# A change to a kernel

A Trainium2 kernel in Tile. Each change is traced through the code before it is run; then its result is given, and at the end why.

## The inputs

From the reference program:

~~~python
D_MODEL = 1024
BATCH = 1
SEQ = 512
DEPTH = 2
CHUNK = 64
N_MIXERS = 2
GLA_HEADS = 4
GLA_DK = D_MODEL // 2
GLA_DV = D_MODEL
GLA_DK_HEAD = GLA_DK // GLA_HEADS
GLA_DV_HEAD = GLA_DV // GLA_HEADS
GLA_GATE_RANK = 16
GLA_GATE_TAU = 16.0
GLA_IN_WIDTH = 2 * GLA_DK + 2 * GLA_DV + GLA_GATE_RANK
ATT_HEADS = 16
ATT_HEAD_DIM = D_MODEL // ATT_HEADS
LEFT_CHUNKS = 8
BAND = (LEFT_CHUNKS + 1) * CHUNK
MAX_REL = 128
N_REL = 2 * MAX_REL + 1
D_FF = 4 * D_MODEL
DEEPNORM_ALPHA = (2.0 * DEPTH) ** 0.25
DEEPNORM_BETA = (8.0 * DEPTH) ** -0.25
LN_EPS = 1e-5
RMS_EPS = 1e-6
NEG_INF = -1e30
N_GLA_LAYERS = (DEPTH + 1) // 2
N_ATT_LAYERS = DEPTH // 2
kernel_name = "hybrid_gla_chunkattn_deepnorm_adaln"
_drawn_inputs = setup_inputs
def setup_inputs(seed: int = 0) -> dict:
    key = jax.random.key(seed)
    ks = jax.random.split(key, 16)
    nrm = lambda k, shape, s: jax.random.normal(k, shape, jnp.float32) * s
    D = D_MODEL
    return {
        "x": nrm(ks[0], (BATCH, SEQ, D), 1.0),
        "c": nrm(ks[1], (BATCH, D), 1.0),
        "w_ada": nrm(ks[2], (DEPTH, D, 6 * D), 0.1 * D ** -0.5),
        "b_ada": nrm(ks[3], (DEPTH, 6 * D), 0.02),
        "ln_g": 1.0 + nrm(ks[4], (DEPTH, 2, D), 0.02),
        "ln_b": nrm(ks[5], (DEPTH, 2, D), 0.02),
        "gla_w_in": nrm(ks[6], (N_GLA_LAYERS, D, GLA_IN_WIDTH), D ** -0.5),
        "gla_w_gk2": nrm(ks[7], (N_GLA_LAYERS, GLA_GATE_RANK, GLA_DK), GLA_GATE_RANK ** -0.5),
        "gla_b_gk": nrm(ks[8], (N_GLA_LAYERS, GLA_DK), 0.1),
        "gla_g_norm": 1.0 + nrm(ks[9], (N_GLA_LAYERS, GLA_HEADS, GLA_DV_HEAD), 0.02),
        "gla_w_out": nrm(ks[10], (N_GLA_LAYERS, GLA_DV, D), DEEPNORM_BETA * GLA_DV ** -0.5),
        "att_w_in": nrm(ks[11], (N_ATT_LAYERS, D, 3 * D), D ** -0.5),
        "att_b_in": nrm(ks[12], (N_ATT_LAYERS, 3 * D), 0.02),
        "att_rel_bias": nrm(ks[13], (N_ATT_LAYERS, ATT_HEADS, N_REL), 0.2),
        "att_w_out": nrm(ks[14], (N_ATT_LAYERS, D, D), DEEPNORM_BETA * D ** -0.5),
        "ff_w1": nrm(jax.random.fold_in(ks[15], 0), (DEPTH, D, D_FF), D ** -0.5),
        "ff_w2": nrm(jax.random.fold_in(ks[15], 1), (DEPTH, D_FF, D), DEEPNORM_BETA * D_FF ** -0.5),
    }
def setup_inputs(seed=0):
    import zlib
    import numpy as np
    out = dict(_drawn_inputs(seed))
    spreads = {}
    factors = {'gla_b_gk': 6.713, 'gla_g_norm': 8.0, 'att_b_in': 7.867, 'att_rel_bias': 7.52}
    for name, (base, spread) in spreads.items():
        noise = np.random.default_rng([zlib.crc32(name.encode()), seed]).standard_normal(out[name].shape)
        drawn = base * np.exp(spread * noise) if base else spread * noise
        out[name] = __import__('jax').numpy.asarray(drawn.astype(out[name].dtype))
    for name, factor in factors.items():
        out[name] = (out[name] * factor).astype(out[name].dtype)
    return out
~~~

## The kernel

This version passes the check below. Parts that the changes do not touch are left out, as marked.

~~~python
from contextlib import ExitStack
import concourse.bass as bass
import concourse.tile as tile
import concourse.bass_isa as bass_isa
from concourse import mybir
from concourse.masks import make_identity
from concourse._compat import with_exitstack
F32 = mybir.dt.float32
F32R = mybir.dt.float32r
U32 = mybir.dt.uint32
AF = mybir.ActivationFunctionType
ALU = mybir.AluOpType
AX = mybir.AxisListType
P = 128
D = 1024
S = 512
KT = D // P
HT = S // 2
ALPHA = 4.0 ** 0.25
LN_EPS = 1e-5
RMS_EPS = 1e-6
NEG = -1e30
TAU = 16.0
C_ADA = 0
C_LNG = 96
C_LNB = 128
C_BGK = 160
C_GN = 164
C_BQ = 172
C_BK = 180
N_COL = 188
SH1, SC1, G1, SH2, SC2, G2 = range(6)
class InOrder:
    def __init__(self, tc, eng):
        self.tc, self.eng, self.prev = tc, eng, None
    def __getattr__(self, name):
        f = getattr(self.eng, name)
        def g(*a, **k):
            r = f(*a, **k)
            i = getattr(r, "ins", None)
            if i is not None:
                if self.prev is not None:
                    self.tc.add_manual_dep(i, self.prev.name,
                                           mybir.DependencyInfo(mybir.DependencyClass.NoSync, mybir.DependencyReason.DATA),
                                           reason="order")
                self.prev = i
            return r
        return g
@with_exitstack
def trunk(ctx, tc, xT, c, ada, cols, gk1, gk2, w_qk, w_v, w_g, w_go, a_qk, a_v, a_bv, a_tab,
          a_win, a_o, f1, f2, out):
    nc = tc.nc
    V, A, G, T = (InOrder(tc, e) for e in (nc.vector, nc.scalar, nc.gpsimd, nc.tensor))
    const = ctx.enter_context(tc.tile_pool(name="const", bufs=1))
    xpool = ctx.enter_context(tc.tile_pool(name="xpool", bufs=1))
    act = ctx.enter_context(tc.tile_pool(name="act", bufs=26))
    rawp = ctx.enter_context(tc.tile_pool(name="rawp", bufs=5))
    wp = ctx.enter_context(tc.tile_pool(name="wp", bufs=4))
    psp = ctx.enter_context(tc.tile_pool(name="psp", bufs=8, space=bass.MemoryType.PSUM))
    uid = [0]
    def nm(s):
        uid[0] += 1
        return f"{s}{uid[0]}"
    def bank():
        return psp.tile([P, S], F32, tag="ps", name=nm("ps"))
    def act_r():
        return act.tile([P, 2, S], F32R, tag="act", name=nm("ar"))
    def act_f():
        return act.tile([P, 2, S], F32, tag="act", name=nm("af"))
    def tt(eng, o, a, b, op):
        eng.tensor_tensor(out=o, in0=a, in1=b, op=op)
    def stt(o, a, s, b, op0, op1):
        V.scalar_tensor_tensor(out=o, in0=a, scalar=s, in1=b, op0=op0, op1=op1)
    def lo_of(eng, o, x, hi):
        return eng.tensor_tensor(out=o, in0=x, in1=hi.bitcast(F32), op=ALU.subtract)
    def mm3(ps, lhs, rhs, start, stop):
        T.matmul(ps, lhs[0], rhs[0], start=start, stop=False)
        T.matmul(ps, lhs[0], rhs[1], start=False, stop=False)
        T.matmul(ps, lhs[1], rhs[0], start=False, stop=stop)
    def tab_ln():
        A.preload_act_table_set("natural_log_exp_and_others")
    col = const.tile([P, N_COL], F32, name="col")
    csil = act.tile([P, D], F32, tag="act", name="csil")
    nc.sync.dma_start(out=csil, in_=c.to_broadcast([P, D]))
    A.activation(out=csil, in_=csil, func=AF.Silu)
    tab_ln()
    xs = [xpool.tile([P, S], F32, name=f"x{k}") for k in range(KT)]
    mods = const.tile([P, 2, 48], F32, name="mods")
    bq8 = const.tile([P, 8], F32, name="bq8")
    eps_rms = const.tile([P, 1], F32, name="eps_rms")
    ident = const.tile([P, P], F32, name="ident")
    ones_c = const.tile([P, P], F32, name="ones_c")
    ones_h = const.tile([P, P], F32, name="ones_h")
    def ada_unit(l, t, k):
        raw = rawp.tile([P, D], F32, tag="raw", name=nm("raw"))
        nc.sync.dma_start(out=raw, in_=ada[l, t * 8 + k])
        if (l, t, k) == (0, SH1, 0):
            nc.sync.dma_start(out=col, in_=cols)
            for ll in range(2):
                for ty in (SC1, G1, SC2, G2):
                    b = C_ADA + ll * 48 + ty * 8
                    G.tensor_scalar(out=col[:, b:b + 8], in0=col[:, b:b + 8], scalar1=1.0, scalar2=None, op0=ALU.add)
            G.tensor_scalar(out=bq8, in0=col[:, C_BQ:C_BQ + 8], scalar1=0.125, scalar2=None, op0=ALU.mult)
        if t == SC1 and l == 0:
            nc.sync.dma_start(out=xs[k], in_=xT[k * P:(k + 1) * P, :])
        i = t * 8 + k
        V.scalar_tensor_tensor(out=raw, in0=raw, scalar=1.0, in1=csil, op0=ALU.mult, op1=ALU.mult,
                               accum_out=mods[:, l, i:i + 1])
        tt(V, mods[:, l, i:i + 1], mods[:, l, i:i + 1], col[:, C_ADA + l * 48 + i:C_ADA + l * 48 + i + 1], ALU.add)
    def mod(l, t, k):
        return mods[:, l, t * 8 + k:t * 8 + k + 1]
    plan = []
    state = {"pos": 0, "look": 0}
    ready_w, ready_f = [], []
    def emit_unit():
        kind, what = plan[state["pos"]]
        state["pos"] += 1
        if kind == "a":
            ada_unit(*what)
            return
        raw = rawp.tile([P, D], F32, tag="raw", name=nm("raw"))
        nc.sync.dma_start(out=raw, in_=what)
        if kind in "ef":
            hi = act.tile([P, D], F32R, tag="act", name=nm("fhi"))
            lo = act.tile([P, D], F32R, tag="act", name=nm("flo"))
        else:
            hi = wp.tile([P, D], F32R, tag="whi", name=nm("whi"))
            lo = wp.tile([P, D], F32R, tag="wlo", name=nm("wlo"))
        if kind == "s":
            for q in range(2):
                A.copy(out=hi[:, q * S:(q + 1) * S], in_=raw[:, q * S:(q + 1) * S])
        else:
            A.copy(out=hi, in_=raw)
        lo_of(G if kind in "ps" else V, lo, raw, hi)
        (ready_f if kind == "f" else ready_w).append((hi, lo))
    def fill(n=None):
        n = state["look"] if n is None else n
        while len(ready_w) < n and state["pos"] < len(plan):
            emit_unit()
    later = []
    def next_w(f=True):
        for _ in range(2):
            if later:
                later.pop(0)()
        fill(1)
        r = ready_w.pop(0)
        if f:
            fill()
        return r
    def add_units(units, adas=(), per=1, kind="w"):
        adas = list(adas)
        for u in units:
            plan.append((kind, u))
            for _ in range(per):
                if adas:
                    plan.append(("a", adas.pop(0)))
        for a in adas:
            plan.append(("a", a))
    def add_out(units, fgs, adas=(), early=False, pool=0):
        adas = list(adas)
        for i, u in enumerate(units):
            if fgs and early and i > 3:
                plan.append(("f", fgs[i - 4]))
            plan.append(("e" if early and i < 4 else "p" if i < pool else "w", u))
            if fgs and not early and 1 < i < 6:
                plan.append(("f", fgs[i - 2]))
            if adas and i < 4:
                plan.append(("a", adas.pop(0)))
        for a in adas:
            plan.append(("a", a))
    def ada_list(l, *ts):
        return [(l, t, k) for t in ts for k in range(8)]
    for k in range(KT):
        plan.append(("a", (0, SH1, k)))
        plan.append(("a", (0, SC1, k)))
        plan.append(("s", w_qk[k]))
    add_units([w_v[k] for k in range(8)], ada_list(0, G1))
    add_units([w_g[k] for k in range(8)], ada_list(0, SC2, SH2), 2, kind="p")
    fg1 = lambda l: [f1[l, m] for m in range(4)]
    add_out([w_go[k] for k in range(8)], fg1(0), pool=2)
    def add_mlp(l, fgs, ad):
        ad = list(ad)
        for m in range(4, 8):
            plan.append(("w", f1[l, m]))
            plan.extend(("a", x) for x in ad[m - 4:m - 3])
        rest = [u for g in range(3) for u in [f2[l, g * 8 + m] for m in range(8)] + [f1[l, g * 8 + 8 + m] for m in range(8)]]
        add_units(rest, ad[4:])
        add_out([f2[l, 24 + m] for m in range(8)], fgs)
    add_mlp(0, [a_qk[0], a_qk[8], a_qk[1], a_qk[9]], ada_list(0, G2) + ada_list(1, SH1, SC1, G1, SC2, SH2, G2))
    add_units([a_v[k] for k in range(8)])
    for p in range(2, 8):
        add_units([a_qk[p], a_qk[8 + p]])
    add_out([a_o[k] for k in range(8)], fg1(1), early=True)
    add_mlp(1, [], [])
    def wk(w, k, n=P):
        return w[0][:, k * n:(k + 1) * n], w[1][:, k * n:(k + 1) * n]
    def uk(u, k, lo=0, hi=S):
        return u[k][:, 0, lo:hi], u[k][:, 1, lo:hi]
    def mtile(u, f=True):
        w = next_w(f)
        ps = bank()
        for k in range(KT):
            mm3(ps, wk(w, k), uk(u, k), k == 0, k == KT - 1)
        return ps
    def ln_cols(l, i, nxt):
# ... lines 206 to 209 left out
        if nxt is not None:
# ... lines 211 to 213 left out
            a1 = const.tile([P, 8], F32, name=nm("a1"))
            b1 = const.tile([P, 8], F32, name=nm("b1"))
            tt(G, a1, g, mS, ALU.mult)
            tt(G, b1, b, mS, ALU.mult)
            tt(G, b1, b1, mH, ALU.add)
            ag = const.tile([P, 8], F32, name=nm("ag"))
            ab = const.tile([P, 8], F32, name=nm("ab"))
            G.tensor_scalar(out=ag, in0=g, scalar1=ALPHA, scalar2=None, op0=ALU.mult)
            G.tensor_scalar(out=ab, in0=b, scalar1=ALPHA, scalar2=None, op0=ALU.mult)
            r.update(a=a1, b1=b1, ag=ag, ab=ab)
        return r
    cur = {}
    def boundary(src, l, gt, open_lnt, mk_cols, fg_evac, events=None, final=False):
        lnc = mk_cols()
        acc = act_f()
        accz, accq = acc[:, 0, :], acc[:, 1, :]
        shs = act_f()
        shift = shs[:, 0, :]
        nsq = [0]
        def sq_of(x, n):
            q = shs[:, 1, 0:n]
            if n < S:
                nsq[0] += 1
                q = shs[:, 1, (nsq[0] % 2) * HT:(nsq[0] % 2 + 1) * HT]
            A.activation(out=q, in_=x, func=AF.Square)
            return q
        pss, wts, left = {}, {}, {}
        def part(m, ks):
            if m not in pss:
                wts[m] = next_w(False)
                pss[m] = bank()
                left[m] = KT
            for k in ks:
                mm3(pss[m], wk(wts[m], k), uk(src, k), left[m] == KT, left[m] == 1)
                left[m] -= 1
        def ev(m):
            stt(xs[m], pss[m], mod(l, gt, m), xs[m], ALU.mult, ALU.add)
            if m == 1:
                tt(V, accz, xs[0], xs[1], ALU.add)
        def shift_mm():
            pm = bank()
            T.matmul(pm, ones_h, accz, start=True, stop=True)
            A.copy(out=shift, in_=pm)
            for j in (4, 5, 6, 7):
                tt(G, xs[j], xs[j], shift, ALU.subtract)
            for j in (0, 1):
                tt(V, xs[j], xs[j], shift, ALU.subtract)
        for e in (events or [(0, range(8)), (1, range(8)), (2, range(8)), "shift", (3, range(8))]):
            if e == "shift":
                shift_mm()
                continue
            if callable(e):
                e()
                continue
            part(*e)
            m = e[0]
            if left[m] == 0:
                ev(m)
                if m < 3:
                    fill(3)
        lnt = open_lnt()
        fill(4)
        ws = [next_w(False) for _ in range(4)]
        for m in (2, 3):
            tt(V, xs[m], xs[m], shift, ALU.subtract)
        tt(V, accz, xs[0], xs[1], ALU.add)
        A.activation(out=accq, in_=xs[0], func=AF.Square)
        tt(G, accq, accq, sq_of(xs[1], S), ALU.add)
        for m in (2, 3):
            tt(V, accz, accz, xs[m], ALU.add)
            tt(G, accq, accq, sq_of(xs[m], S), ALU.add)
        def half_mm(m, hf, ps, j):
            o = ps[:, j * HT:(j + 1) * HT]
            for k in range(KT):
                mm3(o, wk(ws[m - 4], k), uk(src, k, hf * HT, (hf + 1) * HT), k == 0, k == KT - 1)
        def half_ev(m, hf, ps, j):
            hs = slice(hf * HT, (hf + 1) * HT)
            xh = xs[m][:, hs]
            stt(xh, ps[:, j * HT:(j + 1) * HT], mod(l, gt, m), xh, ALU.mult, ALU.add)
            q = sq_of(xh, HT)
            tt(V, accz[:, hs], accz[:, hs], xh, ALU.add)
            tt(V if m == 7 or (final and hf and m > 5) else G, accq[:, hs], accq[:, hs], q, ALU.add)
        st = {}
        def tl(tag, bufs=2):
            return lnt.tile([P, HT], F32, tag=tag, bufs=bufs, name=nm(tag))
        def stats1(hf):
            hs = slice(hf * HT, (hf + 1) * HT)
            ps = bank()
            dm = ps[:, 0:HT]
            qm = ps[:, HT:S]
            T.matmul(dm, ones_c, accz[:, hs], start=True, stop=True)
            T.matmul(qm, ones_c, accq[:, hs], start=True, stop=True)
            d2 = tl("d2")
            A.activation(out=d2, in_=dm, func=AF.Square)
            mn = tl("mn", 1)
            A.copy(out=mn, in_=dm)
            tt(V, xs[0][:, hs], xs[0][:, hs], dm, ALU.subtract)
            ve = tl("ve", 1)
            stt(ve, qm, LN_EPS, d2, ALU.add, ALU.subtract)
            for k in (1, 3, 5, 7):
                tt(G, xs[k][:, hs], xs[k][:, hs], mn, ALU.subtract)
            ln = tl("d2")
            A.activation(out=ln, in_=ve, func=AF.Ln)
            y0 = tl("y0", 1)
            A.activation(out=y0, in_=ln, func=AF.Exp, scale=-0.5)
            for k in (2, 4):
                tt(V, xs[k][:, hs], xs[k][:, hs], dm, ALU.subtract)
            st[hf] = dm, ve, y0
        def stats2(hf):
            hs = slice(hf * HT, (hf + 1) * HT)
            dm, ve, y0 = st[hf]
            t = tl("d2")
            tt(V, t, y0, y0, ALU.mult)
            tt(V, xs[6][:, hs], xs[6][:, hs], dm, ALU.subtract)
            stt(t, t, -0.5, ve, ALU.mult, ALU.mult)
            y = tl("y")
            stt(y, t, 1.5, y0, ALU.add, ALU.mult)
            st[hf] = y
            for k in (1, 3, 5, 7):
                tt(G, xs[k][:, hs], xs[k][:, hs], y, ALU.mult)
        un = None if final else [act_r() for _ in range(KT)]
        us = {}
        def ap1(hf, p):
            ks = (2 * p, 2 * p + 1)
            hs = slice(hf * HT, (hf + 1) * HT)
            k = ks[0]
            tt(V, xs[k][:, hs], xs[k][:, hs], st[hf], ALU.mult)
            for k in ks:
                xh = xs[k][:, hs]
                a1, b1 = lnc["a"][:, k:k + 1], lnc["b1"][:, k:k + 1]
                us[k] = tl("u", 4)
                A.activation(out=un[k][:, 0, hs], in_=xh, func=AF.Identity, scale=a1, bias=b1)
                if k % 2:
                    V.tensor_scalar(out=us[k], in0=xh, scalar1=a1, scalar2=b1, op0=ALU.mult, op1=ALU.add)
                else:
                    A.activation(out=us[k], in_=xh, func=AF.Identity, scale=a1, bias=b1)
        def ap2(hf, p):
            hs = slice(hf * HT, (hf + 1) * HT)
            for k in (2 * p, 2 * p + 1):
                lo_of(V, un[k][:, 1, hs], us[k], un[k][:, 0, hs])
        def out_tile(hf, k, dve):
            hs = slice(hf * HT, (hf + 1) * HT)
            g, b = lnc["g"][:, k:k + 1], lnc["b"][:, k:k + 1]
            if k % 2 == 0:
                tt(V, xs[k][:, hs], xs[k][:, hs], st[hf], ALU.mult)
            o = tl("u", 4)
            if dve:
                V.tensor_scalar(out=o, in0=xs[k][:, hs], scalar1=g, scalar2=b, op0=ALU.mult, op1=ALU.add)
            else:
                A.activation(out=o, in_=xs[k][:, hs], func=AF.Identity, scale=g, bias=b)
            nc.sync.dma_start(out=out[k * P:(k + 1) * P, hs], in_=o)
        pa = {}
        for m in range(4, 8):
            pa[m] = bank()
            half_mm(m, 0, pa[m], 0)
            half_ev(m, 0, pa[m], 0)
        pb = {m: bank() for m in range(4, 8)}
        half_mm(4, 1, pb[4], 0)
        stats1(0)
        stats2(0)
        half_ev(4, 1, pb[4], 0)
        half_mm(5, 1, pb[5], 0)
        if final:
            order = (0, 1, 2, 4, 3, 6, 5, 7)
            for m in (5, 6, 7):
                if m > 5:
# ... lines 380 to 399 left out
        half_ev(7, 1, pb[7], 0)
        fw = [ready_f.pop(0) for _ in range(4)]
        def fg(hf, pf, ks):
            for k in ks:
                for i in range(4):
                    mm3(pf[i // 2][:, (i % 2) * HT:(i % 2 + 1) * HT], wk(fw[i], k), uk(un, k, hf * HT, (hf + 1) * HT),
                        k == 0 and i % 2 == 0, k == KT - 1 and i % 2 == 1)
        fa = [bank(), bank()]
        fg(0, fa, (0, 1))
# ... lines 409 to 421 left out
        for hf, pf in ((0, fa), (1, fb)):
            fill(1 + hf)
            rest = None
            for i in range(4):
                nxt = fg_evac(i, pf[i // 2][:, (i % 2) * HT:(i % 2 + 1) * HT], hf * HT, (hf + 1) * HT, True)
                if rest:
                    rest()
                rest = nxt
            rest()
        for k in range(KT):
            later.append(lambda k=k: A.activation(out=xs[k], in_=xs[k], func=AF.Identity, scale=lnc["ag"][:, k:k + 1],
                                                  bias=lnc["ab"][:, k:k + 1]))
        return un
    def gla():
        es = ExitStack()
        gc = es.enter_context(tc.tile_pool(name="gc", bufs=1))
        gt = es.enter_context(tc.tile_pool(name="gt", bufs=2))
        gk2_sb = gc.tile([48, S], F32, name="gk2_sb")
        gk_raw = gc.tile([P, KT, 16], F32, name="gk_raw")
        gk_sb = gc.tile([48, S], F32, name="gk_sb")
        rmask = gc.tile([P, S], F32, name="rmask")
        sel = gc.tile([P, S], F32, name="sel")
        at = [gc.tile([P, S], F32, name=f"at{i}") for i in range(2)]
        u = [act_r() for _ in range(KT)]
        pss = [bank() for _ in range(8)]
        for k in range(KT):
            w = next_w()
            A.activation(out=u[k][:, 0, :], in_=xs[k], func=AF.Identity, scale=mod(0, SC1, k), bias=mod(0, SH1, k))
            uf = gt.tile([P, S], F32, tag="t1", name=nm("uf"))
            V.tensor_scalar(out=uf, in0=xs[k], scalar1=mod(0, SC1, k), scalar2=mod(0, SH1, k), op0=ALU.mult, op1=ALU.add)
            lo_of(V, u[k][:, 1, :], uf, u[k][:, 0, :])
            for m in range(8):
# ... lines 454 to 458 left out
            if k == 1:
# ... lines 460 to 463 left out
                gk_t = wp.tile([P, D], F32R, tag="whi", name="gk_w")
# ... lines 465 to 491 left out
        A.copy(out=gk_sb, in_=pg[0:48, :])
# ... lines 493 to 497 left out
        def prep(h):
# ... lines 499 to 501 left out
            e = gt.tile([P, S], F32, tag="t1", name=nm("e"))
            A.activation(out=e, in_=pz, func=AF.Abs, bias=bcol)
            L = gt.tile([P, S], F32, tag="t2", name=nm("L"))
# ... lines 505 to 508 left out
            cum = gt.tile([P, 4, P], F32, tag="t3", name=nm("cum"))
            cumf = cum.rearrange("p b t -> p (b t)")
            V.tensor_tensor_scan(out=cumf, data0=rmask, data1=L, initial=0.0, op0=ALU.mult, op1=ALU.add)
            M = gt.tile([P, 4, P], F32, tag="t2", name=nm("M"))
            Mf = M.rearrange("p b t -> p (b t)")
            tt(V, M, cum, cum[:, :, 63:64].to_broadcast([P, 4, P]), ALU.subtract)
            dd = gc.tile([P, 3], F32, name=nm("dec"))
            tt(V, dd, M[:, 0:3, 127:128].rearrange("p a b -> p (a b)"),
               cum[:, 1:4, 63:64].rearrange("p a b -> p (a b)"), ALU.add)
            e1 = gt.tile([P, S], F32, tag="t1", name=nm("e1"))
            e2 = gt.tile([P, S], F32, tag="t3", name=nm("e2"))
# ... lines 520 to 530 left out
        def s1(h):
# ... lines 532 to 547 left out
            kt = gt.tile([P, 3 * P], F32, tag="kt", bufs=2, name=nm("kt"))
# ... lines 549 to 568 left out
        def s3a(h):
# ... lines 570 to 572 left out
            for d in range(2):
# ... lines 574 to 580 left out
                s = gt.tile([P, S], F32, tag="t1", name=nm("s"))
# ... lines 582 to 584 left out
            sqa = gt.tile([P, S], F32, tag="t3", name=nm("sqa"))
            tt(V, sqa, sq[0], sq[1], ALU.add)
            sqs[h] = sqa
        def s3b(h):
            ofs[h] = act_f()
            for d in range(2):
                c0 = C_GN + h * 2 + d
                stt(ofs[h][:, d, :], pos_[h][d], col[:, c0:c0 + 1], ys[h], ALU.mult, ALU.mult)
        o, ys, ofs = [], {}, {}
        def s4a(h):
            pm = bank()
            T.matmul(pm, ones_h, sqs[h], start=True, stop=True)
            y0 = gt.tile([P, S], F32, tag="y0", name=nm("y0"))
            A.activation(out=y0, in_=pm, func=AF.Ln, bias=eps_rms)
            A.activation(out=y0, in_=y0, func=AF.Exp, scale=-0.5)
            ve = gt.tile([P, S], F32, tag="t2", name=nm("ve"))
            V.tensor_scalar(out=ve, in0=pm, scalar1=RMS_EPS, scalar2=None, op0=ALU.add)
            t = gt.tile([P, S], F32, tag="t1", name=nm("t"))
            tt(V, t, y0, y0, ALU.mult)
            stt(t, t, -0.5, ve, ALU.mult, ALU.mult)
            stt(y0, t, 1.5, y0, ALU.add, ALU.mult)
            ys[h] = y0
        def s4b(h):
            rr = [act_r(), act_r()]
            for d in range(2):
                tt(V, sgs[h][:, d, :], sgs[h][:, d, :], ofs[h][:, d, :], ALU.mult)
                A.copy(out=rr[d][:, 0, :], in_=sgs[h][:, d, :])
            for d in range(2):
                lo_of(V, rr[d][:, 1, :], sgs[h][:, d, :], rr[d][:, 0, :])
            o.extend(rr)
        gps = {}
        def gmm(m):
            if m % 2 == 0:
                sgs[m // 2] = act_f()
            gps[m] = mtile(u, m < 6)
        def silu(m):
            A.activation(out=sgs[m // 2][:, m % 2, :], in_=gps[m], func=AF.Silu)
        def vpass(n, hooks):
            pv = [bank() for _ in range(4)]
# ... lines 624 to 630 left out
            for i in range(4):
                if i % 2:
                    V.tensor_copy(v[i][:, n, :], pv[i])
                else:
                    A.copy(out=v[i][:, n, :], in_=pv[i])
        nop = lambda: None
        vpass(0, [lambda: prep(0), lambda: prep(1), nop, nop])
        vpass(1, [lambda: prep(2), lambda: prep(3), lambda: s1(0), lambda: s1(1)])
        seq = {0: [lambda: silu(0), lambda: s2(0)],
               1: [lambda: silu(1), lambda: s3a(0), lambda: s2(1)],
               2: [lambda: silu(2), lambda: s1(2), lambda: s3a(1)],
               3: [lambda: silu(3), lambda: s2(2), lambda: s1(3), tab_ln, lambda: s4a(0), lambda: s4a(1), lambda: s3b(0), lambda: s3b(1)],
               4: [lambda: silu(4), lambda: s2(3), lambda: s3a(2), lambda: s4b(0)],
               5: [lambda: silu(5), lambda: s3a(3), lambda: s4b(1)],
               6: [tab_ln, lambda: s4a(2), lambda: s3b(2), lambda: s4a(3), lambda: fill(3), lambda: s4b(2), lambda: s3b(3), lambda: silu(6)],
               7: [lambda: silu(7), lambda: s4b(3), tab_ln]}
        for m in range(8):
            gmm(m)
            for f in seq[m]:
                f()
        ev = [(0, range(4)), (1, range(4)), (0, (4, 5)), (1, (4, 5)), (0, (6, 7)), (1, (6, 7)), (2, range(8)), (3, range(4)), "shift", (3, range(4, 8))]
        return o, ev, es
    qs, ks = [None] * 8, [None] * 8
    def hi_lo(t, f, h0, h1):
        A.copy(out=t[:, 0, h0:h1], in_=f[:, h0:h1])
        lo_of(V, t[:, 1, h0:h1], f[:, h0:h1], t[:, 0, h0:h1])
    def evac_qk(p, is_k, ps, h0, h1, split=False):
        lst = ks if is_k else qs
        if lst[p] is None:
            lst[p] = act_r()
        t = lst[p]
        f = cur["tmp"].tile([P, S], F32, tag="h32", bufs=2, name=nm("f"))
        if is_k:
            b, sc = col[:, C_BK + p:C_BK + p + 1], 1.0
        else:
            b, sc = bq8[:, p:p + 1], 0.125
        A.activation(out=f[:, h0:h1], in_=ps, func=AF.Identity, scale=sc, bias=b)
        if split:
            return lambda: hi_lo(t, f, h0, h1)
        hi_lo(t, f, h0, h1)
    def att(u):
        es = ExitStack()
        ac = es.enter_context(tc.tile_pool(name="ac", bufs=1))
        ab_ = es.enter_context(tc.tile_pool(name="ab", bufs=2))
        cur["tmp"] = ab_
        vt = [ac.tile([P, 8, 192], F32, name=f"vt{i}") for i in range(4)]
        for i in range(4):
            G.memset(vt[i][:, :, 64:128], 1.0)
        tab_c = ac.tile([P, 16], F32, name="tab_c")
        nc.sync.dma_start(out=tab_c, in_=a_tab.to_broadcast([P, 16]))
        ng = ac.tile([P, 16], F32, name="ng")
        G.tensor_scalar(out=ng, in0=tab_c, scalar1=-1.0, scalar2=None, op0=ALU.mult)
        sab = {}
        def s_pre(h):
            sA, sB = act_f(), act_f()
            b = sB[:, 0, 256:S]
            nc.sync.dma_start(out=b, in_=a_win[h])
            G.memset(b[64:128, 0:64], NEG)
            sab[h] = sA, sB, b
        W = [S, 384, 256, P]
        st, mbs, sps = {}, {}, {}
        def s_mm(h):
            p, r0 = h // 2, (h % 2) * 64
            rows = slice(r0, r0 + 64)
            q, k = qs[p], ks[p]
            pss = [bank()[:, 0:S], bank()[:, 0:384]]
            pl = bank()
            pss += [pl[:, 0:256], pl[:, 256:S]]
            for j in range(4):
                ps = pss[j]
                n = max(W[j], 256)
                mm3(ps[:, 0:n], (k[rows, 0, j * P:(j + 1) * P], k[rows, 1, j * P:(j + 1) * P]),
                    (q[rows, 0, S - n:S], q[rows, 1, S - n:S]), True, True)
            sps[h] = pss
        def s_a(h):
            sA, sB, b = sab[h]
            sAf = sA.rearrange("p a b -> p (a b)")
            s = [sAf[:, 0:S], sAf[:, S:S + 384], sB[:, 0, 0:256], sAf[:, S + 384:2 * S]]
            for j in range(4):
                ps = sps[h][j]
                off = max(W[j], 256) - W[j]
                nb = min(W[j], 256)
                stt(s[j][:, 0:nb], ps[:, off:off + nb], ng[:, h:h + 1], b[:, 0:nb], ALU.add, ALU.add)
                if W[j] > 256:
                    A.copy(out=s[j][:, 256:W[j]], in_=ps[:, 256:W[j]])
            mx = sB[:, 1, :]
            V.tensor_copy(mx[:, 0:P], s[0][:, 0:P])
            tt(V, mx[:, P:S], s[0][:, P:S], s[1], ALU.max)
            tt(V, mx[:, 256:S], mx[:, 256:S], s[2], ALU.max)
            tt(V, mx[:, 384:S], mx[:, 384:S], s[3], ALU.max)
            mb = ab_.tile([P, S], F32, tag="mb", name=nm("mb"))
            G.partition_all_reduce(mb, mx, P, bass_isa.ReduceOp.max)
            tt(G, s[0], s[0], mb, ALU.subtract)
            st[h] = (s, sAf)
            mbs[h] = mb
        def s_b(h):
            s_b1(h)
            s_b2(h)
        def s_b1(h):
            s, sAf = st[h]
            mb = mbs[h]
            tt(V, s[1], s[1], mb[:, P:S], ALU.subtract)
            tt(V, s[2], s[2], mb[:, 256:S], ALU.subtract)
            tt(V, s[3], s[3], mb[:, 384:S], ALU.subtract)
        def s_b2(h):
            s, sAf = st[h]
            A.activation(out=sAf, in_=sAf, func=AF.Exp)
            A.activation(out=s[2], in_=s[2], func=AF.Exp)
        def pv(h):
            p = h // 2
            c0 = (h % 2) * 64
            ps = bank()
            s = st[h][0]
            for j in range(4):
                T.matmul(ps[:, j * P:S], vt[j][:, p, c0:c0 + P], s[j], start=(j == 0), stop=(j == 3))
            return ps
        o = []
        fin = {}
        def fin1(p, pa, pb):
            s = ab_.tile([P, S], F32, tag="h32", name=nm("s"))
            A.copy(out=s[0:64, :], in_=pa[64:128, :])
            A.copy(out=s[64:128, :], in_=pb[0:64, :])
            y = ab_.tile([P, S], F32, tag="mb", name=nm("y"))
            A.activation(out=y, in_=s, func=AF.Ln)
            A.activation(out=y, in_=y, func=AF.Exp, scale=-1.0)
            fin[p] = s, y, pa, pb
        def fin2(p):
            s, y, pa, pb = fin[p]
            tt(V, s, s, y, ALU.mult)
            V.tensor_scalar(out=s, in0=s, scalar1=-1.0, scalar2=2.0, op0=ALU.mult, op1=ALU.add)
            tt(V, y, y, s, ALU.mult)
            tt(V, s[0:64, :], pa[0:64, :], y[0:64, :], ALU.mult)
            tt(V, s[64:128, :], pb[64:128, :], y[64:128, :], ALU.mult)
        def fin3(p):
            s = fin[p][0]
            r = act_r()
            A.copy(out=r[:, 0, :], in_=s)
            lo_of(V, r[:, 1, :], s, r[:, 0, :])
            o.append(r)
        def finish(p, pa, pb):
            fin1(p, pa, pb)
            fin2(p)
            fin3(p)
        bv = act_f()
        nc.sync.dma_start(out=bv.rearrange("p a b -> p (a b)"), in_=a_bv.to_broadcast([P, D]))
        def vpass(n, hooks):
# ... lines 777 to 784 left out
            for i in range(4):
                ov = vt[i][:, n * 4:(n + 1) * 4, :].rearrange("p a (b c) -> p a b c", c=64)[:, :, 0:3:2, :]
                tt(V, ov, pvb[i].rearrange("p (a b c) -> p a b c", b=2, c=64),
                   bv[:, n, :].rearrange("p (a b c) -> p a b c", b=2, c=64), ALU.add)
        def both(*fs):
            def f():
                for x in fs:
                    x()
            return f
        nop = lambda: None
        s_pre(0)
        s_pre(1)
        vpass(0, [nop, nop, lambda: s_mm(0), lambda: s_a(0)])
        vpass(1, [lambda: s_mm(1), both(lambda: s_b(0), lambda: s_a(1)), nop, nop])
        prev = None
        for p in range(6):
            pq = mtile(u, False)
            s_pre(2 * p + 2)
            s_pre(2 * p + 3)
            if prev:
                fin1(*prev)
                fin2(p - 1)
            s_b1(2 * p + 1)
            s_mm(2 * p + 2)
            evac_qk(p + 2, 0, pq, 0, S)
            if prev:
                fin3(p - 1)
            s_a(2 * p + 2)
            s_b2(2 * p + 1)
            if p < 5:
                fill(2)
            pk = mtile(u, False)
            s_mm(2 * p + 3)
            evac_qk(p + 2, 1, pk, 0, S)
            s_a(2 * p + 3)
            s_b1(2 * p + 2)
            s_b2(2 * p + 2)
            fill(2)
            prev = (p, pv(2 * p), pv(2 * p + 1))
        s_pre(14)
        s_pre(15)
        hold = {}
        def e_pv(h):
            def f():
                hold[h] = pv(h)
            return f
        def t1():
            s_mm(14)
            fin1(*prev)
            fin2(5)
            s_b1(13)
            s_a(14)
            fin3(5)
            s_b2(13)
            fill(3)
        def t2():
            s_mm(15)
            s_b1(14)
            s_a(15)
            s_b2(14)
        ev = [t1, (0, range(5)), t2, e_pv(12), e_pv(13), lambda: fill(3), lambda: fin1(6, hold[12], hold[13]), lambda: fin2(6),
              lambda: fin3(6), lambda: s_b(15), (1, range(6)), (0, (5,)), (2, range(6)),
              e_pv(14), e_pv(15), lambda: finish(7, hold[14], hold[15]), lambda: fill(2), (3, range(7)),
              (0, (6, 7)), (1, (6, 7)), (2, (6, 7)), (3, (7,)), "shift"]
        return o, ev, es
    def mlp_fns():
        hs = []
        def evac_h(i, ps, h0, h1, split=False):
            if i == len(hs):
                hs.append(act_r())
            h = hs[i]
            f = cur["tmp"].tile([P, S], F32, tag="h32", bufs=2, name=nm("h32"))
            r = cur["tmp"].tile([P, S], F32, tag="r32", bufs=2, name=nm("r32"))
            A.activation(out=r[:, h0:h1], in_=ps, func=AF.Relu)
            tt(V, f[:, h0:h1], r[:, h0:h1], r[:, h0:h1], ALU.mult)
            if split:
                return lambda: hi_lo(h, f, h0, h1)
            hi_lo(h, f, h0, h1)
        def run(u, l):
            for g in range(4):
                for m in range(8):
                    if g or m >= 4:
                        evac_h(g * 8 + m, mtile(u), 0, S)
                cur = hs[g * 8:g * 8 + 8]
                if g < 3:
                    for m in range(8):
                        ps = mtile(cur)
                        stt(xs[m], ps, mod(l, G2, m), xs[m], ALU.mult, ALU.add)
            return hs[24:]
        return evac_h, run
    def opener(es, n):
        def f():
            if es is not None:
                es.close()
            e = ExitStack()
            cur["es"] = e
            cur["tmp"] = e.enter_context(tc.tile_pool(name=f"lnt{n}", bufs=1))
            return cur["tmp"]
        return f
    def same():
        return cur["tmp"]
    o, ev, es = gla()
    evac_h, run = mlp_fns()
    u = boundary(o, 0, G1, opener(es, 0), lambda: ln_cols(0, 0, (0, SH2, SC2)), evac_h, ev)
    hs = run(u, 0)
    u = boundary(hs, 0, G2, same, lambda: ln_cols(0, 1, (1, SH1, SC1)),
                 lambda i, ps, h0, h1, split: evac_qk(i // 2, i % 2, ps, h0, h1, split))
    cur["es"].close()
    o, ev, es = att(u)
    evac_h, run = mlp_fns()
    u = boundary(o, 1, G1, opener(es, 1), lambda: ln_cols(1, 0, (1, SH2, SC2)), evac_h, ev)
    hs = run(u, 1)
    boundary(hs, 1, G2, same, lambda: ln_cols(1, 1, None), None, final=True)
    cur["es"].close()
def kernel(**inputs):
    import numpy as np
    import concourse.bacc as bacc
    from concourse.bass_utils import run_bass_kernel_spmd
    a = {k: np.asarray(v) for k, v in inputs.items()}
    cont = np.ascontiguousarray
    def mt(w):
        k, m = w.shape
        return w.reshape(k // (8 * P), 8, P, m // P, P).transpose(0, 3, 2, 1, 4).reshape(-1, P, 8 * P)
    def half(w):
        return w.reshape(4, 2, P, 2, S).transpose(3, 0, 2, 1, 4).reshape(8, P, 2 * S)
    colsT = lambda v: v.reshape(-1, P).T
    gw = a["gla_w_in"][0]
    aw = a["att_w_in"][0]
    tab = a["att_rel_bias"][0]
    idx = np.clip(np.arange(256)[None, :] - np.arange(P)[:, None], -128, 128) + 128
    d = {
        "xT": a["x"][0].T,
        "c": a["c"],
        "ada": a["w_ada"].transpose(0, 2, 1).reshape(2, 48, P, D),
        "cols": np.concatenate([colsT(a["b_ada"]), colsT(a["ln_g"]), colsT(a["ln_b"]), colsT(a["gla_b_gk"]),
                                colsT(a["gla_g_norm"]), colsT(a["att_b_in"][0, :2 * D])], axis=1),
        "gk1": gw[:, 3072:].reshape(8, P, 16).transpose(1, 0, 2),
        "gk2": a["gla_w_gk2"][0],
        "w_qk": gw[:, :D].reshape(8, P, D),
        "w_v": half(gw[:, D:2 * D]),
        "w_g": mt(gw[:, 2 * D:3 * D]),
        "w_go": mt(a["gla_w_out"][0]),
        "a_qk": mt(aw[:, :2 * D]),
        "a_v": half(aw[:, 2 * D:]),
        "a_bv": a["att_b_in"][:, 2 * D:],
        "a_tab": tab[:, 256][None, :],
        "a_win": tab[:, idx],
        "a_o": mt(a["att_w_out"][0]),
        "f1": np.stack([mt(w) for w in a["ff_w1"]]),
        "f2": np.stack([mt(w) for w in a["ff_w2"]]),
    }
    d = {k: cont(v) for k, v in d.items()}
    nc = bacc.Bacc("TRN2", target_bir_lowering=False, num_devices=1)
    args = [nc.dram_tensor(k, v.shape, mybir.dt.from_np(v.dtype), kind="ExternalInput").ap() for k, v in d.items()]
    args.append(nc.dram_tensor("out", (D, S), F32, kind="ExternalOutput").ap())
    with tile.TileContext(nc) as tc:
# ... lines 941 to 944 left out
~~~

## The check

Each version is built for the chip and then run in the instruction-level simulator with its race detector on. The run must end, and the outputs must be finite and agree with the reference within bounds. A version can fail by a data race, a semaphore race, a deadlock, NaN or inf, wrong values, a read of memory that it has not written, or a refusal by the build. The simulator fills memory that was never written with NaN and refuses most reads of bytes that still belong to an earlier tile. Tile gives a tile its slot at its first write; tiles of one tag take their slots in the order in which the code first writes them, while other ready work may be reordered; a deadlock over slots is found when the kernel is built. The race detector takes semaphore waits and drains, with what follows from them, as order. Queue order serves between TensorE's matmuls and transposes, except in the row-tile case below; on another engine it does not order a compute instruction's write after an earlier compute instruction's read, whatever the distance. It also counts as data races, when nothing orders them, two engines on one PSUM bank and 32-partition quadrant, reads included; two matmuls from different row tiles of one tiling mode into one bank and quadrant; and two Pool instructions in which different Q7 cores both read or both write the same 16 partitions, the cores being counted from each operand's start partition. A wait on an engine's compute instruction covers its earlier compute instructions. Most reads of SBUF or PSUM bytes last written under another tensor's name are refused, padding included.

## Change 1, to the kernel above

~~~diff
--- before.py
+++ after.py
@@ -154,8 +154,6 @@
             for _ in range(per):
                 if adas:
                     plan.append(("a", adas.pop(0)))
-        for a in adas:
-            plan.append(("a", a))
     def add_out(units, fgs, adas=(), early=False, pool=0):
         adas = list(adas)
         for i, u in enumerate(units):
@@ -182,9 +180,8 @@
         ad = list(ad)
         for m in range(4, 8):
             plan.append(("w", f1[l, m]))
-            plan.extend(("a", x) for x in ad[m - 4:m - 3])
         rest = [u for g in range(3) for u in [f2[l, g * 8 + m] for m in range(8)] + [f1[l, g * 8 + 8 + m] for m in range(8)]]
-        add_units(rest, ad[4:])
+        add_units(rest, ad)
         add_out([f2[l, 24 + m] for m in range(8)], fgs)
     add_mlp(0, [a_qk[0], a_qk[8], a_qk[1], a_qk[9]], ada_list(0, G2) + ada_list(1, SH1, SC1, G1, SC2, SH2, G2))
     add_units([a_v[k] for k in range(8)])
~~~

### Trace

1. The diff, hunk by hunk.
 - Hunk 1, `add_units`: the trailing `for a in adas: plan.append(("a", a))` goes. It touches only the Python list `plan`, and through it the `ada_unit` calls that write columns of `mods` ([128, 2, 48], pool `const`) with `raw` tiles of `rawp`.
 - Hunk 2, `add_mlp`: the line that put `ad[m - 4:m - 3]` after each of four `f1` units goes.
 - Same hunk: `add_units(rest, ad[4:])` becomes `add_units(rest, ad)`.
 No tile, bank, tag, shape or engine changes; only which "a" entries stand in `plan`, and where.

2. Question: do the other callers of `add_units` lose anything? `add_units([w_v...], ada_list(0, G1))` has 8 units, per 1, 8 adas: all are popped. `add_units([w_g...], ada_list(0, SC2, SH2), 2, kind="p")` has 8 units, per 2, 16 adas: all are popped. The `a_v` and `a_qk` calls pass no adas. These lists are unchanged. SH1 and SC1 of layer 0 are put in directly by the `for k in range(KT)` loop. `add_out` keeps its own tail loop.

3. `add_mlp(0, ...)`: `ada_list(0, G2)` gives 8 entries and `ada_list(1, SH1, SC1, G1, SC2, SH2, G2)` gives 48, so `ad` has 56. `rest` has 3 groups of 8 + 8, so 48 units.
 Before: 4 entries stood in the m loop, 52 reached `add_units`, 48 were paired and the tail loop appended the last 4. Total 56.
 After: 56 reach `add_units`, per is 1, 48 are popped, and 8 remain in the local list and are lost.

4. Which 8? Indices 0-7 are (0, G2), 8-15 (1, SH1), 16-23 (1, SC1), 24-31 (1, G1), 32-39 (1, SC2), 40-47 (1, SH2), 48-55 (1, G2). First trip: `f2[0,0]` takes (0, G2, 0). A middle trip, unit 24, takes (1, G1, 0). Last trip, unit 47, takes (1, SH2, 7). Dropped: (1, G2, 0) to (1, G2, 7).

5. Question: does another call supply them? `add_mlp(1, [], [])` has an empty list, and `add_out([a_o...], fg1(1), early=True)` passes no adas. No printed entry names (1, G2, k).

6. Question: does anything else write these columns of `mods`? With i = t * 8 + k and G2 = 5 they are `mods[:, 1, 40:48]`. The printed writers are the `accum_out=mods[:, l, i:i + 1]` and the following `tt(V, mods[:, l, i:i + 1], ...)`, both in `ada_unit`. The tile comes from `const` with bufs=1 and no memset is printed. So the eight columns, 32 bytes per partition, are never written.

7. Who reads them? `run(u, 1)`, group 0: `stt(xs[m], ps, mod(l, G2, m), xs[m], ALU.mult, ALU.add)` with l = 1, m = 0 takes `mods[:, 1, 40:41]` as its per-partition scalar operand. All 8 columns are read in each of the three groups, and `boundary(hs, 1, G2, same, ...)` reads them again in `ev` and `half_ev`. The read is certain on every schedule. The simulator's fill would make the product NaN, which spreads into `xs[0]` and the output.

8. Question: does the build object earlier? The tile `mods` has other writers, such as columns of layer 0, so it gets its slot; the `plan` loop ends normally at `state["pos"] < len(plan)`. `next_w` pops weights, whose number is unchanged. `rawp` sees 8 fewer tiles, each loaded and consumed in its own unit. No slot cycle follows from that.

9. Question: are the shifted entries still in time? (0, G2, m) now follows `f2[0,m]`, where it used to be four units earlier. `mtile` calls `next_w`, which runs `fill()` to `state["look"]`; with look at least 1, unit m+1 is emitted before the `stt`, and (0, G2, m) stands before it in `plan`. The assignment of look beyond 0 is not printed, so this point stays open; were it 0, the consequence would be a read ahead of its write as well. (1, SH1) and (1, SC1) sit at indices 8-23, emitted well before the `ln_cols(0, 1, (1, SH1, SC1))` boundary. (1, G1), (1, SC2) and (1, SH2) are all in by unit 47, before layer 1's attention boundary.

10. Weighing: the certain fault is the unwritten `mods[:, 1, 40:48]`, first read by layer 1's MLP. The NaN in the output is its consequence; the read comes first. No race or deadlock arises from the change. The forecast is a read of memory never written.

Verdict before the run: it reads memory that it has not written, or goes out of bounds (chance of passing: 2 in 100).

### Result

The version read memory that it had not written, or went out of bounds.

~~~text
RuntimeError: Attempt to read data for sbuf tensor mods_86 (id: 16) accessed memory that's uninitialized
~~~

## Trying a fix

Steps 3 to 6 found it: the uninitialized sbuf tensor mods_86 is `mods`, whose columns `mods[:, 1, 40:48]` lost their eight entries. A repair must plan all 56; per 2 offers 96 places, without a tail that keeps `csil` alive in `add_out`. Other printed lists fit.

~~~diff
--- before.py
+++ after.py
@@ -182,5 +182,5 @@
             plan.append(("w", f1[l, m]))
         rest = [u for g in range(3) for u in [f2[l, g * 8 + m] for m in range(8)] + [f1[l, g * 8 + 8 + m] for m in range(8)]]
-        add_units(rest, ad)
+        add_units(rest, ad, 2)
         add_out([f2[l, 24 + m] for m in range(8)], fgs)
     add_mlp(0, [a_qk[0], a_qk[8], a_qk[1], a_qk[9]], ada_list(0, G2) + ada_list(1, SH1, SC1, G1, SC2, SH2, G2))
~~~

With two entries after each unit, 28 of the 48 units take all 56, so (1, G2, 7) is planned long before layer 1 and both removals stay. Tile counts match the original, and `csil` gives up its slot sooner. Denser use of the five `raw` slots adds no cycle visible in the printed order. The open risk is `look`: were it 0, (0, G2, 0) would be written after its first read. Chance of passing: 88 in 100.

The patched version passed the check.

The pass confirms that planning all 56 entries cures the fault; the patched version was not run on a chip. No order is added. It gives up the one-entry-per-unit spacing, not the two removals. Restoring the tail of `add_units` would be another place, at the price of a removal. "a tail that keeps `csil` alive in `add_out`" does not fit that tail: its entries stood before those of `add_out`.

## Why change 1 failed

Most reads of unwritten memory are refused, this one included; the message and the stated check give the rule. Before the change, four entries in the loop over m, 48 paired ones and the four of the tail wrote each of these 56 columns of `mods` before its reader. By the code a chip would be harmed too: the gate is never computed and leftover SBUF bytes scale the MLP output (not run).

The trace in hindsight. The forecast before the first run was right. Steps 3 to 6 decided it, and their counts hold on recount.
Step 10 says "The NaN in the output is its consequence"; the run stopped at the refused read, so no NaN was shown.
Step 9 rested on the unprinted assignment of `look` and left the timing of `(0, G2, m)` open. The patched version leaves `look` as it was and still places `(0, G2, 0)` after `f2[0,0]`, so its pass speaks against that doubt in the simulator. For m above 0 it plans the entry earlier than the failing version did, so its pass does not test that placement. Step 6 limits itself to printed writers; the message names `mods` but no columns, and the columns follow from the count of entries.

To carry over. When a change to a work planner removes the loop that appends leftover entries, count entries against slots for every caller, and check that each dropped entry's output column still has a writer before its reader.
